# A change to a kernel

A Trainium2 kernel in raw Bass. Each change is traced through the code before it is run; then its result is given, and at the end why.

## The inputs

From the reference program:

~~~python
D_MODEL = 1024
BATCH = 1
SEQ = 512
DEPTH = 1
EPS = 1e-6
NEG_INF = -1e30
A_HEADS = 8
A_HEAD_DIM = 64
A_WIDTH = A_HEADS * A_HEAD_DIM
DILATED_PATTERNS = ((128, 1), (512, 4), (2048, 16))
A_BLOCK = 64
REL_BUCKETS = 32
REL_MAX_DISTANCE = 1024
B_HEADS = 8
B_Q_LORA = 256
B_KV_LORA = 128
B_QK_NOPE = 64
B_QK_ROPE = 32
B_V_DIM = 64
B_WIDTH = B_HEADS * B_V_DIM
ROPE_THETA = 10000.0
B_Q_BLOCK = 128
MIX_WIDTH = A_WIDTH + B_WIDTH
IN_PROJ_WIDTH = 3 * A_WIDTH + B_Q_LORA + B_KV_LORA + B_QK_ROPE
N_GROUPS = 4
EXPERTS_PER_GROUP = 8
N_EXPERTS = N_GROUPS * EXPERTS_PER_GROUP
TOP_K_IN_GROUP = 2
EXPERT_FF = 256
MOE_BLOCK = 128
HG_HEADS = 8
HG_DK = 128
HG_DV = D_MODEL // HG_HEADS
HG_DIM_K = HG_HEADS * HG_DK
HG_DIM_V = HG_HEADS * HG_DV
RET_HEADS = 4
RET_DK = 256
RET_DV = 256
RET_DIM_K = RET_HEADS * RET_DK
RET_DIM_V = RET_HEADS * RET_DV
ROPE_BASE = 10000.0
MAX_POS_OFFSET = 4096
CHUNK = 64
N_EXPERTS_2 = N_GROUPS * EXPERTS_PER_GROUP
TOP_K = 2
D_EXPERT = 512
def setup_inputs(seed=0):
    out = dict(first_inputs(seed))
    for name, value in second_inputs(seed + 1).items():
        if name != "x":
            out[name + "_2"] = value
    return out
def setup_inputs(seed=0):
    import zlib
    import numpy as np
    out = dict(_drawn_inputs(seed))
    spreads = {}
    factors = {'b_router_group': 4.236, 'b_router_expert': 5.145, 'b_group_2': 3.414}
    for name, (base, spread) in spreads.items():
        noise = np.random.default_rng([zlib.crc32(name.encode()), seed]).standard_normal(out[name].shape)
        drawn = base * np.exp(spread * noise) if base else spread * noise
        out[name] = __import__('jax').numpy.asarray(drawn.astype(out[name].dtype))
    for name, factor in factors.items():
        out[name] = (out[name] * factor).astype(out[name].dtype)
    return out
~~~

## The kernel

This version passes the check below. Parts that the changes do not touch are left out, as marked.

~~~python
from contextlib import ExitStack
import itertools
import numpy as np
import concourse.bass as bass
from concourse import mybir
F32 = mybir.dt.float32
I32 = mybir.dt.int32
ALU = mybir.AluOpType
ACT = mybir.ActivationFunctionType
AX_X = mybir.AxisListType.X
P = 128
SEQ = 512
NT = SEQ // P
D = 1024
KD = D // P
# ... lines 16 to 18 left out
NEG = -1.0e30
# ... lines 20 to 22 left out
REL_BUCKETS, REL_MAX = 32, 1024
B_HEADS, Q_LORA, KV_LORA, NOPE, ROPE, V_DIM = 8, 256, 128, 64, 32, 64
# ... lines 25 to 37 left out
GROUPS, PER_GROUP = 4, 8
EXPERTS = GROUPS * PER_GROUP
LOGITS = GROUPS + EXPERTS
SLOTS = 64
# ... lines 42 to 48 stand in the diff
PAIRS_ALL = PAIRS_MAIN + PAIRS_SPARE
BLOCK_PLACE = sorted([*range(EXPERTS), *DOUBLE])
LAST_BLOCK = [max(n for n, p in enumerate(BLOCK_PLACE) if p == q) for q in range(EXPERTS)]
STEPS = 2 * NT
# ... lines 53 to 56 left out
    def up(self, k=1):
        self.n += k
        return self.sem, k
# ... lines 60 to 67 left out
def bucket_table():
    rel = (SEQ - 1) - np.arange(2 * SEQ)
    half, exact = REL_BUCKETS // 2, REL_BUCKETS // 4
    n = np.abs(rel)
    large = exact + (np.log(np.maximum(n, 1) / exact) / np.log(REL_MAX / exact) * (half - exact)).astype(np.int32)
    bucket = np.where(rel > 0, half, 0) + np.where(n < exact, n, np.minimum(large, half - 1))
# ... lines 74 to 78 left out
def rope_tables():
    half = ROPE // 2
# ... lines 81 to 88 left out
def route_rows():
    e = np.arange(EXPERTS)
    place = np.arange(1, SLOTS + 1)
# ... lines 92 to 129 left out
def build(nc, A, out):
    ctx = ExitStack()
    with ctx:
# ... lines 133 to 136 left out
        bank = [ctx.enter_context(nc.psum_tensor(f"bank{b}", [P, 512], F32)) for b in range(8)]
        table_dram = nc.dram_tensor("bias_table_dram", (A_HEADS, 2 * SEQ), F32, kind="Internal").ap()
        ident = sb("ident", [P, P])
        xres = sb("xres", [P, NT, D])
        hT = sb("hT", [P, KD, SEQ])
# ... lines 142 to 197 left out
        ones = sb("ones", [P, P])
# ... lines 199 to 201 left out
        x_out, sixth_gu_in, sixth_down_in = sem("x_out"), sem("sixth_gu_in"), sem("sixth_down_in")
# ... lines 203 to 265 left out
        bn = sb("bn", [P, NT, 2, 6])
# ... lines 267 to 289 left out
        bias_in, spread, table_out = sem("bias_in"), sem("spread"), sem("table_out")
# ... lines 291 to 293 left out
        dve_own, act_own, pool_own = Count(sem("dve_own")), Count(sem("act_own")), Count(sem("pool_own"))
# ... lines 295 to 303 left out
        c_done, c_ready, c_root, cn_ready, ct_done, ct_ready = (
            sem(n) for n in ("c_done", "c_ready", "c_root", "cn_ready", "ct_done", "ct_ready"))
# ... lines 306 to 308 left out
        wo_done, x1_ready, final_out = sem("wo_done"), sem("x1_ready"), sem("final_out")
# ... lines 310 to 321 left out
        def attention_pe(pe):
            def project(p, c, part=0, parts=1):
                if c == 0:
                    pe.wait_ge(w_pair_in[p % 2], 48 * (p // 2) + 48)
                if p and part == 0:
                    pe.wait_ge((q_ready, k_ready, v_ready)[c], p)
                    if p == PAIRS - 1:
                        pe.wait_ge(c_ready, NT)
# ... lines 330 to 395 left out
            def latents(i):
# ... lines 397 to 401 left out
                else:
                    pe.wait_ge(c_ready, i - 1)
# ... lines 404 to 407 left out
            def turn_latents(c):
                wide = P if c < 3 else 96
                if c == 0:
                    pe.wait_ge(cn_ready, NT)
# ... lines 412 to 446 left out
            def sum_squares(branch):
# ... lines 448 to 453 left out
                pe.matmul(bank[7 - 2 * branch][:, :], ones[:, :], squares[:, 0, :], start=True, stop=True).then_inc(ssq_done, 1)
# ... lines 455 to 584 left out
        def attention_dve(dve):
# ... lines 586 to 629 left out
            def prepare_latents():
                dve.wait_ge(latent_in, 112)
                dve.wait_ge(c_ready, NT)
# ... lines 633 to 642 left out
                for i in range(NT):
                    dve.tensor_scalar(cn[:, i, 0:Q_LORA], ctok[:, i, 0:Q_LORA], stat[:, 2 * i:2 * i + 1], None, ALU.mult)
                    dve.tensor_scalar(cn[:, i, Q_LORA:3 * P], ctok[:, i, Q_LORA:3 * P], stat[:, 2 * i + 1:2 * i + 2], None,
                                      ALU.mult).then_inc(cn_ready, 1)
# ... lines 647 to 701 left out
        def attention_act(act):
            def queries(p):
                act.wait_ge(proj_done, 3 * p + 1)
                act.activation(qb[0:64, p % 2, 0, :], bank[6][0:64, :], ACT.Copy, scale=Q_SCALE[0])
                act.activation(qb[64:P, p % 2, 1, :], bank[6][64:P, :], ACT.Copy, scale=Q_SCALE[0]).then_inc(q_ready, 1)
            def queries_b(p, j):
                act.wait_ge(up_done, 3 * (p - PAIRS) + j + 1)
                act.activation(qbuf[BUFFER[p]][0:NOPE, j, :], bank[6 + j][0:NOPE, :], ACT.Copy, scale=Q_SCALE[1]).then_inc(q_ready, 1)
# ... lines 710 to 720 left out
            def values(p):
                act.wait_ge(proj_done, 3 * p + 3)
                act.activation(vA[:, :, p * P:(p + 1) * P], bank[5][:, :].rearrange("p (a b) -> p a b", a=NT),
                               ACT.Copy).then_inc(v_ready, 1)
# ... lines 725 to 731 left out
            def copy_turned(p, i):
# ... lines 733 to 736 left out
                act.activation(PT[:, 0, i % 2, :], bank[2][:, :], ACT.Copy).then_inc(pt_ready[0], 1)
            def outputs(p):
                act.wait_ge(av_done, NT * (p + 1))
                act.activation(outT[:, p, :], bank[4][:, :], ACT.Copy).then_inc(out_copied, 1)
            def latents(i):
                act.wait_ge(c_done, i + 1)
                act.activation(ctok[:, i, :], bank[6 + i % 2][:, 0:C_WIDTH], ACT.Copy).then_inc(c_ready, 1)
                act.wait_ge(c_ready, i + 1)
# ... lines 745 to 763 left out
            for p in range(LAST):
# ... lines 765 to 793 left out
                elif p == 2:
                    outputs(p)
                    for i in range(NT):
                        act.wait_ge(vb_done, i + 1)
                        act.activation(vB[:, i, :], bank[6 + i % 2][:, :], ACT.Copy).then_inc(vb_ready, 1)
# ... lines 799 to 814 left out
            for i in range(NT):
                act.wait_ge(x1_ready, 2 * i + 2)
# ... lines 817 to 848 left out
        def fold_act(act, s, i):
            for h in range(2):
                act.wait_ge(tr_done, (s * NT + i) * 2 + h + 1)
                act.activation(hT[:, 4 * h:4 * h + 4, i * P:(i + 1) * P],
                               bank[4 + (i % 2) * 2 + h][:, :].rearrange("p (a b) -> p a b", a=NT), ACT.Copy).then_inc(hT_ready, 1)
        def transposes_pe(pe, s, i, src, waits):
            waits(pe, i)
            for h in range(2):
                if i >= 2:
                    pe.wait_ge(hT_ready, (s * NT + i - 2) * 2 + h + 1)
                for k in range(4):
                    last = pe.transpose(bank[4 + (i % 2) * 2 + h][:, k * P:(k + 1) * P],
                                        src(i)[:, 4 * h + k:D:KD], ident[:, :])
# ... lines 862 to 867 left out
        SMALLS = P + ROUTE + (KD + 1) * LOGITS
        smalls_at = 19 * 1024 - SMALLS
        class Moe:
            def __init__(m, layer, ff, weights, smalls, pool_at):
                m.layer, m.ff, m.fc = layer, ff, ff // P
                m.w_gate, m.w_up, m.w_down = (A[w] for w in weights)
                m.before = smalls[:, 0:P]
# ... lines 875 to 877 left out
                m.r_key, m.r_gkey, m.r_start, m.r_limit, m.r_block, m.r_place = (
                    m.route[:, a:b] for a, b in itertools.pairwise(
                        (0, EXPERTS, LOGITS, LOGITS + BLOCKS, ROUTE - 2 * SLOTS - SPARE, ROUTE - 2 * SLOTS, ROUTE)))
                m.r_first = m.r_start[:, 0:EXPERTS]
                m.r_place = m.r_place.rearrange("p (a s) -> p a s", a=2)
                at = pool_at
                m.xg, at = cut(at, 2, D)
                m.xgT, at = cut(at, 2, KD, P)
                m.sg, at = cut(at, ff)
                m.h, at = cut(at, ff)
# ... lines 888 to 893 stand in the diff
                m.x_rows = m.yg[:, 0:NT, :] if layer == 1 else work[:, pool_at:pool_at + NT * D].rearrange("p (a n) -> p a n", a=NT)
                m.x_wide = m.x_rows.rearrange("p a (k q) -> p a q k", k=KD)
                m.both, m.start, m.room, m.last, m.top, m.ahead = (
                    m.h[:, a * EXPERTS:b * EXPERTS] for a, b in itertools.pairwise((0, 1, 2, 3, 5, 6, 8)))
                m.ahead = m.ahead.rearrange("p (a e) -> p a e", a=2)
                m.last = m.last.rearrange("p (a e) -> p a e", a=2)
                m.diag = m.xg[:, 0, :].rearrange("p (c i t) -> p c i t", c=2, i=NT)
                m.key, at = cut(at, NT, 2)
# ... lines 902 to 904 left out
                m.a1, at = cut(at, NT, EXPERTS)
                m.a2, at = cut(at, NT, EXPERTS)
                m.aa, at = cut(at, NT + 1, EXPERTS)
                m.me, at = cut(at, NT, EXPERTS)
                m.t1, at = cut(at, NT, EXPERTS)
                m.spot, _ = cut(at, 4, 2 * NT)
                m.goh, at = cut(at, NT, GROUPS)
                m.gt, at = cut(at, NT, GROUPS)
                m.ex, at = cut(at, NT, 5)
                m.mx, at = cut(at, 8, NT)
# ... lines 915 to 943 left out
                m.x_dram = nc.dram_tensor(f"x_rows{layer}", (SEQ, D), F32, kind="Internal").ap()
                m.y_dram = nc.dram_tensor(f"y_rows{layer}", (4 * SEQ, D // 2), F32, kind="Internal").ap()
                (m.xt_done, m.xt_ready, m.gu_done, m.sg_ready, m.h_ready, m.ht_done, m.ht_ready, m.d_done,
                 m.y_ready) = (sem(f"{n}_{layer}") for n in
                               "xt_done xt_ready gu_done sg_ready h_ready ht_done ht_ready d_done y_ready".split())
                m.xg_in = [sem(f"xg_in{i}_{layer}") for i in range(2)]
                m.y_out = [sem(f"y_out{i}") for i in range(2)] if layer == 1 else [y_out20, y_out21]
                m.gu_in = ((gains_in, 112), (bias_in, 32), (w_pair_in[0], 24 * PAIRS), (w_pair_in[1], 24 * PAIRS), (ident_in, 16), (sixth_gu_in, 0)) if layer == 1 else [
                    (hg_in[c], 16 * G_HEADS) for c in range(3)]
                m.down_in = [*((x_in[i], 16) for i in range(NT)), (gain_in, 16), (sixth_down_in, 0)] if layer == 1 else [
                    (hg_in[3], 16 * G_HEADS), (hg_in[4], 16 * G_HEADS), (ret_in[0], 16 * R_HEADS)]
                m.past = layer - 1
                m.r_done, m.route_done = (48, 64) if layer == 1 else (48 + 64 * GROUPS, 128)
            def slot(m, place):
                return place % m.n_slots, place // m.n_slots + 1
            def spare_slots(m, i, q, b):
                if m.layer == 1:
                    return tuple((2 - 2 * b + s, q - EXPERTS // 4 + 6 + b) for s in range(2))
                return (0, i - PAIRS_MAIN + 12), (1, i - PAIRS_MAIN + 12)
        moe1 = Moe(1, 256, ("w_gate", "w_up", "w_down"), stream[:, 22528:22528 + SMALLS], 0)
        moe1.gain = gains[:, 2, :]
        moe2 = Moe(2, 512, ("w1_2", "w3_2", "w2_2"), work[:, smalls_at:smalls_at + SMALLS], 0)
# ... lines 966 to 971 stand in the diff
                last = pe.matmul(bank[1][:, j * EXPERTS:end], ones[:, :],
                                 m.aa[:, 0:NT + 1 - j, :].rearrange("p a b -> p (a b)"), start=False, stop=j == NT)
            last.then_inc(rank_done, 1)
# ... lines 975 to 980 stand in the diff
                dve.wait_ge(*dve_own.now())
            def over(x, n):
                return x.unsqueeze(2).to_broadcast([P, NT, n])
            def rows(r, n):
                return r.unsqueeze(1).to_broadcast([P, NT, n])
            def first_of_equals(out, x, top, key, n, tmp):
                step(dve.tensor_reduce(top, x, AX_X, ALU.max))
                step(dve.tensor_tensor(tmp, x, over(top, n), ALU.is_equal))
                step(dve.tensor_tensor(tmp, tmp, rows(key, n), ALU.mult))
                step(dve.tensor_reduce(m.mx[:, 7, :], tmp, AX_X, ALU.max))
                step(dve.tensor_tensor(out, rows(key, n), over(m.mx[:, 7, :], n), ALU.is_equal))
            gl, el = m.lg[:, :, 0:GROUPS], m.lg[:, :, GROUPS:]
            dve.wait_ge(lg_done, m.past + 1)
            dve.wait_ge(r_in, m.r_done)
# ... lines 995 to 1023 stand in the diff
            for n in (1, 0):
                step(dve.tensor_reduce(m.top[:, n:n + 1], m.one[:, some], AX_X, ALU.max))
                step(dve.tensor_tensor(m.last[:, n, some], m.one[:, some],
                                       m.top[:, n:n + 1].to_broadcast([P, EXPERTS - FIXED]), ALU.is_equal))
                if n:
                    step(dve.scalar_tensor_tensor(m.one[:, some], m.last[:, n, some], NEG, m.one[:, some], ALU.mult, ALU.add))
# ... lines 1030 to 1032 left out
            step(dve.scalar_tensor_tensor(m.start, m.ove, -float(SLOTS), m.r_first, ALU.mult, ALU.add))
            for n, at in enumerate((DOUBLE[0], DOUBLE[1] - 1)):
                step(dve.tensor_scalar(m.ahead[:, n, :], m.start, float(at * SLOTS), 2.0 * SLOTS, ALU.is_ge, ALU.mult))
# ... lines 1036 to 1039 left out
            for n in range(2):
                step(dve.scalar_tensor_tensor(m.start, m.last[:, n, :], float((DOUBLE[n] + n) * SLOTS), m.start, ALU.mult, ALU.add))
            step(dve.tensor_scalar(m.room, m.both, float(SLOTS), float(SLOTS), ALU.mult, ALU.add))
            lim = BLOCKS_PER_EXPERT - 1
            step(dve.tensor_tensor(m.cmp, m.cnt.unsqueeze(2).to_broadcast([P, EXPERTS, lim]),
                                   m.r_limit.unsqueeze(1).to_broadcast([P, EXPERTS, lim]), ALU.is_gt))
            step(dve.tensor_reduce(m.nov, m.cmp, AX_X, ALU.add))
            step(dve.tensor_tensor(m.nov, m.nov, m.both, ALU.max))
            step(dve.tensor_tensor(m.nov, m.nov, m.both, ALU.subtract))
            step(dve.tensor_tensor_scan(m.ove, m.one, m.nov, 0.0, ALU.mult, ALU.add))
            step(dve.tensor_tensor(m.dif, m.ove, m.nov, ALU.subtract))
# ... lines 1051 to 1056 stand in the diff
            step(dve.tensor_tensor(m.t1, m.t1, rows(m.start, EXPERTS), ALU.add))
            for c, a in enumerate((m.a1, m.a2)):
                step(dve.tensor_tensor(m.me, m.t1, a, ALU.mult))
                step(dve.tensor_reduce(m.dest[:, c, :], m.me, AX_X, ALU.add))
        def lists_dve(dve, m):
            def step(ins):
                ins.then_inc(*dve_own.up())
                dve.wait_ge(*dve_own.now())
            def wide(x, *n):
                for _ in n[1:]:
                    x = x.unsqueeze(2)
                return x.unsqueeze(2).to_broadcast([P, 2 * NT, *n])
            dest = m.dest.rearrange("p a b -> p (a b)")
            spot, odd, start, turn = (m.spot[:, n, :] for n in range(4))
            step(dve.tensor_scalar(turn, dest, 0.5 / SLOTS, 0.25 / SLOTS - 0.5, ALU.mult, ALU.add))
            step(dve.tensor_scalar(turn, turn, ROUND, None, ALU.add))
            step(dve.tensor_scalar(turn, turn, -ROUND, None, ALU.add))
            step(dve.scalar_tensor_tensor(spot, turn, -2.0 * SLOTS, dest, ALU.mult, ALU.add))
            step(dve.tensor_scalar(odd, spot, float(SLOTS), None, ALU.is_ge))
            step(dve.scalar_tensor_tensor(spot, odd, -float(SLOTS), spot, ALU.mult, ALU.add))
            dve.tensor_tensor(start, dest, spot, ALU.subtract).then_inc(*dve_own.up())
            step(dve.tensor_scalar(turn, spot, -2.0, SLOTS - 1.0, ALU.mult, ALU.add))
            step(dve.tensor_tensor(turn, turn, odd, ALU.mult))
            step(dve.scalar_tensor_tensor(spot, spot, 1.0, turn, ALU.add, ALU.add))
            dve.tensor_tensor(m.at_place, wide(spot, 2, SLOTS), m.r_place[:, 0:1, :].unsqueeze(1).to_broadcast([P, 2 * NT, 2, SLOTS]),
                              ALU.is_equal).then_inc(*dve_own.up())
            step(dve.tensor_tensor(m.at_block, wide(start, BLOCKS), m.r_start.unsqueeze(1).to_broadcast([P, 2 * NT, BLOCKS]),
                                   ALU.is_equal))
            dve.tensor_tensor(m.at_block, m.at_block, wide(m.number, BLOCKS), ALU.mult).then_inc(spread, 1)
        def index_dve(dve, m):
            def step(ins):
                ins.then_inc(*dve_own.up())
                dve.wait_ge(*dve_own.now())
            entry = bank[7][:, 0:BLOCKS]
            dve.wait_ge(*after(numbered, m.past + 1))
            step(dve.tensor_scalar(m.second, entry, -0.5 - SEQ, -float(SEQ), ALU.is_ge, ALU.mult))
            for h in range(2):
                half = slice(h * 64, h * 64 + 64)
# ... lines 1095 to 1099 left out
            def step(ins):
                ins.then_inc(*dve_own.up())
                dve.wait_ge(*dve_own.now())
# ... lines 1103 to 1132 left out
        def clear_dve(dve, m):
# ... lines 1134 to 1137 left out
            dve.tensor_scalar(m.number, m.number, 2.0 * SEQ, None, ALU.subtract).then_inc(*dve_own.up())
# ... lines 1139 to 1154 left out
        def blocks_needed(eng, m):
            eng.wait_ge(routed, m.past + 1)
# ... lines 1157 to 1162 left out
        def experts_sp(sp, m, first_of=lambda p: p):
# ... lines 1164 to 1173 left out
            def listed_expert(n):
                sp.wait_ge(routed, m.past + 1)
                return sp.value_load(m.blk_i[0:1, bass.ds(n, 1)], min_val=0, max_val=EXPERTS - 1)
            def place(p):
# ... lines 1178 to 1194 left out
        def load_results(sp, m):
            rows = m.y_dram.rearrange("(c i p h) n -> i p c (h n)", c=2, i=NT, h=2)
            sp.wait_ge(y_landed, m.past + 1)
            for i in range(NT):
                sp.dma_start(m.yg[:, i::NT, :], rows[i]).then_inc(result_in[i][0], 16)
        def experts_pool(pool, m):
            def gather(i):
                pool.wait_ge(m.xt_done, i - 1)
# ... lines 1203 to 1209 left out
            pool.wait_ge(x_out, 16 * NT * (m.past + 1))
            pool.wait_ge(*after(first_in, m.past + 1))
# ... lines 1212 to 1216 left out
            pool.wait_ge(routed, m.past + 1)
# ... lines 1218 to 1234 left out
        def tokens_pe(pe, m, b):
            for k in range(KD):
                last = pe.transpose(bank[k // 4][:, k % 4 * P:(k % 4 + 1) * P], m.xg[:, b, k * P:(k + 1) * P], ident[:, :])
            last.then_inc(m.xt_done, 1)
        def spread_pe(pe, m):
# ... lines 1240 to 1249 stand in the diff
            for n in range(2 * NT):
                last = pe.matmul(bank[7][:, 0:BLOCKS], m.at_place[:, n].rearrange("p a s -> p (a s)"), m.at_block[:, n, :],
                                 start=n == 0, stop=n == 2 * NT - 1)
            last.then_inc(numbered[0], 1)
        def hidden_pe(pe, m, b, s, slot):
            mine, other = s * 64, 64 - s * 64
            for k in range(KD):
                tokens = m.xgT[:, b, k, s * SLOTS:(s + 1) * SLOTS]
# ... lines 1258 to 1260 left out
        def turn_both_pe(pe, m, i):
            pe.wait_ge(m.h_ready, i * 2 + 2)
            for c in range(m.fc):
                last = pe.transpose(bank[6][:, c * P:(c + 1) * P], m.h[:, c::m.fc], ident[:, :])
            last.then_inc(m.ht_done, 2)
        def turn_hidden_pe(pe, m, i, s):
            mine = slice(s * 64, s * 64 + 64)
            pe.wait_ge(m.h_ready, i * 2 + s + 1)
            for c in range(m.fc):
                last = pe.transpose(bank[6 + s][:, c * SLOTS:(c + 1) * SLOTS], m.h[mine, c::m.fc], ident[mine, mine])
            last.then_inc(m.ht_done, 1)
        def down_pe(pe, m, s, slot, chunks):
            for c in chunks:
                for half in range(2):
                    last = pe.matmul(bank[4 + s][half * 64:half * 64 + 64, :], m.hT[:, c, s * SLOTS:(s + 1) * SLOTS],
                                     m.wd[slot][:, c, half * 512:(half + 1) * 512], start=c == 0, stop=c == m.fc - 1)
            if c == m.fc - 1:
                last.then_inc(m.d_done, 1)
        def experts_pe(pe, m):
# ... lines 1280 to 1282 left out
            def hidden_of(i, b, s, place):
                slot, use = place
                pe.wait_ge(m.gu_in[slot][0], use * 32 + m.gu_in[slot][1])
                hidden_pe(pe, m, b, s, slot)
            def down_of(i, s, place, y_free, chunks=every):
                slot, use = place
# ... lines 1289 to 1294 left out
            def pair(i, b, slots, y_free, tokens, both=False):
                def hidden(s):
                    hidden_of(i, b, s, slots[s])
                def down(s, chunks):
                    down_of(i, s, slots[s], y_free, chunks)
                pe.wait_ge(m.xt_ready, i + 1)
                hidden(0)
                if both:
                    hidden(1)
# ... lines 1304 to 1312 stand in the diff
                    down(0, every[:mid])
                    turn_hidden_pe(pe, m, i, 1)
                    down(0, every[mid:])
                down(1, every)
# ... lines 1317 to 1352 left out
        def sums_pe(pe, m):
            half = lambda a, n: a[:, n * 512:(n + 1) * 512]
# ... lines 1355 to 1368 left out
        def last_norm_dve(dve, m, i):
            t = m.yg[:, i, :]
            dve.wait_ge(*after(summed, i + 1))
            for n in range(2):
                part = xres[:, i, n * 512:(n + 1) * 512]
                dve.scalar_tensor_tensor(part, part, ALPHA, bank[2 * i + n][:, :], ALU.mult, ALU.add,
                                         accum_out=bn[:, i, n, 0:1]).then_inc(half_out[0], 1)
            dve.wait_ge(*after(half_out, 2 * i + 2))
            dve.tensor_scalar(mv[:, i, 0:1], bn[:, i, 0, 0:1], bn[:, i, 1, 0:1], -1.0 / D, ALU.add, ALU.mult).then_inc(mean_ready[0], 1)
# ... lines 1378 to 1381 left out
        def experts_act(act, m):
            def gate_of(i, s, y_free):
# ... lines 1384 to 1387 left out
                act.activation(m.sg[mine:mine + 64, :], bank[2 + s][other:other + 64, 0:m.ff], ACT.Silu).then_inc(m.sg_ready, 1)
            def result(i, y_free):
# ... lines 1390 to 1392 left out
                act.activation(m.y[:, 0, :], bank[4][:, :], ACT.Copy).then_inc(m.y_ready, 1)
# ... lines 1394 to 1407 left out
        def tokens_dve(dve, m, i, b, first_bank=0):
            dve.wait_ge(m.xt_done, i + 1)
            for half in range(2):
                src = bank[first_bank + half][:, :].rearrange("p (k t) -> p k t", k=4)
                dst = m.xgT[:, b, 4 * half:4 * half + 4, :]
                if m.gain is None:
                    last = dve.tensor_copy(dst, src)
                else:
                    last = dve.tensor_tensor(dst, src, m.gain[:, 4 * half:4 * half + 4].unsqueeze(2).to_broadcast([P, 4, P]),
                                             ALU.mult)
            last.then_inc(m.xt_ready, 1)
        def experts_dve(dve, m, scale_rows=lambda: None):
            def gated(i, s, y_free):
# ... lines 1421 to 1424 left out
                dve.tensor_tensor(m.h[mine, :], bank[2 + s][mine, 0:m.ff], m.sg[mine, :], ALU.mult).then_inc(m.h_ready, 1)
# ... lines 1426 to 1443 left out
            def body(i, b):
# ... lines 1445 to 1450 left out
                tokens_dve(dve, m, i + 1, 1 - b)
                turned(i, 1)
                result(i, True)
            def ending(i, b):
# ... lines 1455 to 1457 left out
                tokens_dve(dve, m, i + 1, 1 - b)
# ... lines 1459 to 1465 left out
            def further(i, q, b):
                tokens_dve(dve, m, i, 1 - b)
                gated(i, 0, True)
                gated(i, 1, True)
# ... lines 1470 to 1478 stand in the diff
            turns(body, ending)
            spare(dve, blocks_needed(dve, m), further)
        def view(start, *dims):
# ... lines 1482 to 1492 left out
        def hg_proj(pe, x, c, part, parts, to=6):
            if part == 0:
                pe.wait_ge(hg_in[c], x * 16 + 16)
            if c < 4:
                n = KD // parts
                for k in range(part * n, part * n + n):
                    last = pe.matmul(bank[4 + c % 2][:, :], w_hg[:, c, k, :], hT[:, k, :], start=k == 0, stop=k == KD - 1)
            else:
                n = NT // parts
                for i in range(part * n, part * n + n):
                    for k in range(KD):
                        last = pe.matmul(bank[to][:, i * P:(i + 1) * P], hT[:, k, i * P:(i + 1) * P], w_hg[:, c, k, :],
# ... lines 1505 to 1507 left out
        def after(part, n):
            return part[0], part[1] + n
# ... lines 1510 to 1550 left out
        def hg_pe(pe):
# ... lines 1552 to 1558 left out
            def head(h, more):
# ... lines 1560 to 1619 left out
                pe.matmul(bank[2][:, :], ones[:, :], sqr, start=True, stop=True).then_inc(h_nm, 1)
# ... lines 1621 to 1623 left out
        def hg_act(act):
# ... lines 1625 to 1634 left out
            def values(b):
                act.activation(V, four_tiles(bank[b]), ACT.Copy).then_inc(h_V, 1)
# ... lines 1637 to 1645 left out
            def first_product(h, pair):
                act.wait_ge(*product_no(h, "AB"[pair] + "1"))
                act.activation(hg_out[pair][:, 0, 0:256], bank[HG_BANKS[pair][0]][:, 0:256], ACT.Copy).then_inc(h_first[0], 1)
            def level_keys(h, n):
# ... lines 1650 to 1655 left out
                act.activation(dst, both_keys(b), ACT.Copy).then_inc(h_keys, 1)
            def head(h, more):
# ... lines 1658 to 1661 left out
                act.activation(tiles_diag, four_tiles(bank[0]), ACT.Copy).then_inc(h_base, 1)
# ... lines 1663 to 1674 left out
                act.activation(pairs_off, bank[0][:, :].rearrange("p (a b t) -> p a b t", a=2, b=2), ACT.Copy).then_inc(h_far, 1)
                for back in range(2):
                    act.wait_ge(l_done, h * 11 + 10 + back)
                    act.activation(attnT[:, 2 * back:2 * back + 2, (1 - back) * 256:(2 - back) * 256],
                                   bank[1 + back][:, :].rearrange("p (a t) -> p a t", a=2), ACT.Copy).then_inc(h_far, 1)
# ... lines 1680 to 1692 left out
            def step(ins):
                ins.then_inc(*dve_own.up())
                dve.wait_ge(*dve_own.now())
# ... lines 1696 to 1721 left out
            def step(ins):
                ins.then_inc(*dve_own.up())
                dve.wait_ge(*dve_own.now())
# ... lines 1725 to 1734 left out
        def hg_dve(dve):
            dve.wait_ge(lb_in, 96)
            dve.tensor_tensor(head_row[:, 4, :], head_row[:, 5, :], head_row[:, 4, :], ALU.subtract).then_inc(lb_ready, 1)
# ... lines 1738 to 1795 left out
            def head(h, more, own, ahead=False):
# ... lines 1797 to 1842 left out
                dve.tensor_tensor(oTh[:, bass.ds(h, 1), :], sqr.unsqueeze(1), root.unsqueeze(1), ALU.mult).then_inc(h_fin, 1)
                if more:
                    gates(h + 1, joint[0][:, 1, :])
            with dve.Fori(0, G_HEADS - 2) as h:
                dve_own.loop(h, 4 + LEVELS)
                head(h, True, dve_own, True)
            dve_own.loop_end(G_HEADS - 2)
# ... lines 1850 to 1855 stand in the diff
            a, b = (((0, 1), (0, 0)), ((1, 1), (0, 1)), ((1, 1), None), ((1, 0), None))[n]
            if n >= 2:
                dve.wait_ge(*own.now())
            other = hT_part[b] if b else hT_sum[0 if n == 2 else 1]
            dve.tensor_tensor(hT_sum[(0, 2, 1, 3)[n]], hT_part[a], other, ALU.subtract).then_inc(*own.up())
        def branch_x_sum(dve, side, n, own):
# ... lines 1862 to 1864 left out
            dve.tensor_tensor(out, x, y, ALU.subtract).then_inc(*own.up())
# ... lines 1866 to 1871 left out
        def weight_sums(dve, w, sums, own):
            dve.tensor_tensor(sums[2], w(0, 0), w(1, 0), ALU.subtract).then_inc(*own.up())
# ... lines 1874 to 1876 left out
            dve.tensor_tensor(sums[1], sums[0], w(0, 0), ALU.subtract).then_inc(*own.up())
            dve.wait_ge(*own.now())
            dve.tensor_tensor(sums[3], w(0, 1), sums[1], ALU.subtract).then_inc(sums_of[0], 1)
# ... lines 1880 to 1883 left out
        def five_products(pe, w, sums, banks, t, third_free=None, part=hT_part, x_sum=hT_sum):
            one, two, three = (bank[b][:, 0:256] for b in banks)
# ... lines 1886 to 1901 left out
        def copy_first(act, banks, t, out):
            act.wait_ge(*after(part_done, t * 7 + 1))
            act.activation(out[:, 0, 0:256], bank[banks[0]][:, 0:256], ACT.Copy).then_inc(part_copied[0], 1)
# ... lines 1905 to 2030 left out
        def ret_dve(dve):
# ... lines 2032 to 2040 left out
            def rotate_joint(x, q, out, done, own):
# ... lines 2042 to 2048 left out
                dve.tensor_tensor(out[:, 0, :], out[:, 0, :], even, ALU.subtract).then_inc(*own.up())
# ... lines 2050 to 2154 left out
        def merge_dve(dve):
# ... lines 2156 to 2177 left out
                    dve.wait_ge(*dve_own.now())
                    dve.tensor_tensor(to, to, side, ALU.add).then_inc(m_ready, 1)
            for i in range(NT):
                for n in (2 * i, 2 * i + 1):
# ... lines 2182 to 2196 stand in the diff
            dve.tensor_scalar(stat[:, i:i + 1], mv[:, i, 1:2], LN_EPS, None, ALU.add).then_inc(var_ready, 1)
            dve.scalar_tensor_tensor(x, x, mv[:, i, 0:1], rows[0], ALU.subtract, ALU.mult).then_inc(*dve_own.up())
            root_tile_dve(dve, r, i)
            dve.scalar_tensor_tensor(x, x, stat[:, i:i + 1], rows[1], ALU.mult, ALU.add).then_inc(ln_ready, 1)
# ... lines 2201 to 2207 left out
        def out_pe(pe, m, s, src, w, norm_src, ready):
            def project(i):
                for h in range(2):
                    n = 2 * i + h
                    if n >= 4:
                        pe.wait_ge(x1_ready, 2 * NT * m.past + n - 3)
# ... lines 2214 to 2219 left out
            def logits(i):
                pe.wait_ge(hT_ready, (s * NT + i) * 2 + 2)
                if i == 0:
                    pe.wait_ge(r_in, m.r_done)
                    pe.wait_ge(x1_ready, 2 * NT * m.past + 5)
# ... lines 2225 to 2238 left out
        def _(sp):
            sp.dma_start(ident[:, :], A["c_ident"]).then_inc(ident_in, 16)
# ... lines 2241 to 2288 left out
            for n, r in ((0, "w_router_group"), (GROUPS, "w_router_expert")):
                cols = A[r].shape[1]
                sp.dma_start(moe1.w_r[:, :, n:n + cols], A[r].rearrange("(p k) n -> p k n", k=KD)).then_inc(r_in, 16)
            sp.dma_start(moe1.b_r, A["b_router"].partition_broadcast(P).rearrange("p a n -> p (a n)")).then_inc(r_in, 16)
            sp.dma_start(moe1.before, A["c_before"]).then_inc(route_in, 16)
            sp.dma_start(moe1.route, A["c_route"]).then_inc(route_in, 16)
# ... lines 2295 to 2301 left out
            for i in range(NT):
                sp.wait_ge(normed, NT + i + 1)
                sp.dma_start(moe1.x_dram[i * P:(i + 1) * P, :], moe1.x_rows[:, i, :]).then_inc(x_out, 16)
            for e in (2, 3):
                load_expert(sp, moe1, e, e)
            load_gate_up(sp, moe1, 4, 4)
            sp.wait_ge(lg_done, 1)
            load_down(sp, moe1, 4, 4)
            load_down(sp, moe1, 5, 5)
# ... lines 2311 to 2315 left out
            def load_decay(h):
                sp.dma_start(decay.unsqueeze(1), A["c_decay"][bass.ds(h, 1)].rearrange("a p n -> p a n")).then_inc(decay_in, 16)
# ... lines 2318 to 2326 left out
            sp.dma_start(head_row[:, 4:6, :].rearrange("p a h -> p (a h)"), col(A["hg_lb_logits_2"]),
                         allow_slow_non_contiguous=True).then_inc(lb_in, 16)
            sp.dma_start(rates[:, :], A["c_rates"]).then_inc(lb_in, 16)
# ... lines 2330 to 2336 stand in the diff
            for c in range(5):
                load_hg(0, c)
            sp.wait_ge(mixed, NT)
            sp.dma_start(sinr.bitcast(I32), A["positions_2"].partition_broadcast(P).rearrange("p a n -> p (a n)")).then_inc(lb_in, 16)
# ... lines 2341 to 2352 left out
            sp.dma_start(moe2.before, A["c_before"]).then_inc(route_in, 16)
            sp.dma_start(moe2.route[:, LOGITS:], A["c_route"][:, LOGITS:]).then_inc(route_in, 16)
            sp.wait_ge(shift_ready, 1)
            turned = [sp.value_load(turn_i[0:1, g:g + 1], min_val=0, max_val=GROUPS - 1) for g in range(GROUPS)]
            sp.dma_start(moe2.route[:, 0:EXPERTS], A["c_keys"][:, bass.ds(turned[0] * PER_GROUP, EXPERTS)]).then_inc(route_in, 16)
            sp.dma_start(moe2.route[:, EXPERTS:LOGITS], A["c_keys"][:, bass.ds(turned[0] + 2 * EXPERTS, GROUPS)]).then_inc(route_in, 16)
            group_cols = A["w_group_2"].rearrange("(p k) n -> p k n", k=KD)
            expert_cols = A["w_router_2"].rearrange("(p k) n -> p k n", k=KD)
            for g, t in enumerate(turned):
                there = GROUPS + g * PER_GROUP
# ... lines 2363 to 2366 left out
                sp.dma_start(moe2.b_r[:, there:there + PER_GROUP], bias_rows[:, bass.ds(t * PER_GROUP + GROUPS, PER_GROUP)]).then_inc(r_in, 16)
# ... lines 2368 to 2403 left out
            for i in range(NT):
                sp.wait_ge(*after(x_laid, i + 1))
                sp.dma_start(moe2.x_dram[i * P:(i + 1) * P, :], moe2.x_rows[:, i, :]).then_inc(x_out, 16)
# ... lines 2407 to 2444 left out
        def _(act):
# ... lines 2446 to 2456 left out
            for i in range(NT):
                act.wait_ge(mixed, i + 1)
                act.activation(moe1.xg[:, 0, :], xres[:, i, :], ACT.Square, accum_out=stat[:, i:i + 1]).then_inc(*act_own.up())
# ... lines 2460 to 2467 left out
            for i in range(NT):
                root_tile_act(act, 5, i)
                act.wait_ge(ln_ready, i + 1)
                act.activation(moe2.x_wide[:, i], xres[:, i, :].rearrange("p (q k) -> p q k", k=KD), ACT.Copy).then_inc(x_laid[0], 1)
# ... lines 2472 to 2479 left out
        def _(dve):
            dve.memset(relb[REL_BUCKETS:REL_BUCKETS + 1, :], 1.0).then_inc(fills_ready, 1)
            dve.memset(zeros[:, :], 0.0).then_inc(fills_ready, 1)
            dve.memset(ones[:, :], 1.0).then_inc(fills_ready, 1)
# ... lines 2484 to 2500 left out
            for half in range(2):
                dve.wait_ge(table_mm, 1)
                dve.tensor_copy(table[:, half * SEQ:(half + 1) * SEQ], bank[half][0:A_HEADS, :]).then_inc(table_ready, 1)
# ... lines 2504 to 2506 left out
            for i in range(NT):
                for n in (2 * i, 2 * i + 1):
                    dve.wait_ge(wo_done, n + 1)
                    half = xres[:, i, (n % 2) * 512:(n % 2 + 1) * 512]
                    dve.tensor_tensor(half, half, bank[out_bank[i][n % 2]][:, :], ALU.add).then_inc(x1_ready, 1)
# ... lines 2512 to 2566 left out
    up = arrays.pop("w_q_up").reshape(Q_LORA, B_HEADS, NOPE + ROPE)
# ... lines 2568 to 2578 left out
~~~

## The check

Each version is built for the chip and then run in the instruction-level simulator with its race detector on. The run must end, and the outputs must be finite and agree with the reference within bounds. A version can fail by a data race, a semaphore race, a deadlock, NaN or inf, wrong values, a read of memory that it has not written, or a refusal by the build. The simulator fills memory that was never written with NaN and refuses most reads of bytes that still belong to an earlier tile.

## Change 1, to the kernel above

~~~diff
--- before.py
+++ after.py
@@ -42,7 +42,7 @@
 BLOCKS_PER_EXPERT = -(-SEQ // SLOTS)
 MOST_SPARE = 2 * SEQ // (SLOTS + 1)
 SPARE = MOST_SPARE + MOST_SPARE % 2
-FIXED, DOUBLE = 7, (10, 21)
+FIXED, DOUBLE = 8, (10, 21)
 BLOCKS = EXPERTS + 2 + SPARE
 ROWS = BLOCKS * SLOTS
 PAIRS_MAIN, PAIRS_SPARE = EXPERTS // 2 + 1, SPARE // 2
@@ -888,6 +888,7 @@
                 m.hT, at = cut(at, m.fc, P)
                 m.y, at = cut(at, 2, D // 2)
                 m.place = m.y[:, 0, :].rearrange("p (i a s) -> p i a s", i=NT, a=2)
+                m.first_rows = (m.xg[:, 0, 0:512], m.xg[:, 0, 512:]) if layer == 1 else (m.sg, m.hT.rearrange("p a b -> p (a b)"))
                 m.at_place = m.xg[:, 0, :].rearrange("p (n a s) -> p n a s", n=2 * NT, a=2)
                 m.at_block = m.xg[:, 1, 0:2 * NT * BLOCKS].rearrange("p (n b) -> p n b", n=2 * NT)
                 m.yg, at = cut(at, 2 * NT, D)
@@ -966,6 +967,11 @@
         moe2.gain = None
         def route_pe(pe, m):
             pe.wait_ge(picked, 2 * m.past + 1)
+            two = bank[1][:, 256:256 + 2 * NT].rearrange("p (a e) -> p a e", e=2)
+            pe.matmul(two, m.before, m.aa[:, 0:NT, 0:2], start=True, stop=False)
+            for j in range(1, NT):
+                last = pe.matmul(two[:, j:, :], ones[:, :], m.aa[:, 0:NT - j, 0:2], start=False, stop=j == NT - 1)
+            last.then_inc(rank_done, 1)
             end = (NT + 1) * EXPERTS
             pe.matmul(bank[1][:, 0:end], m.before, m.aa.rearrange("p a b -> p (a b)"), start=True, stop=False)
             for j in range(1, NT + 1):
@@ -975,6 +981,9 @@
         def route_act(act, m):
             act.wait_ge(picked, 2 * m.past + 2)
             act.activation(m.ex[:, :, :], m.ex[:, :, :], ACT.Exp).then_inc(exp_out, 1)
+            for h in range(2):
+                act.wait_ge(*after(first_rows, 2 * m.past + h + 1))
+                act.activation(m.first_rows[h], bank[6 + h][:, :], ACT.Copy).then_inc(first_laid[0], 1)
         def route_dve(dve, m):
             def step(ins):
                 ins.then_inc(*dve_own.up())
@@ -995,29 +1004,29 @@
             step(dve.tensor_tensor(m.lg[:, :, :], bank[0][:, 0:NT * LOGITS].rearrange("p (a b) -> p a b", a=NT),
                                    rows(m.b_r, LOGITS), ALU.add))
             first_of_equals(m.goh, gl, m.mx[:, 0, :], m.r_gkey, GROUPS, m.gt)
-            step(dve.tensor_tensor(m.ex[:, :, 0:GROUPS], gl, over(m.mx[:, 0, :], GROUPS), ALU.subtract))
             step(dve.tensor_scalar(m.gt, m.goh, -NEG, NEG, ALU.mult, ALU.add))
             four = lambda x: x.rearrange("p a (g e) -> p a g e", g=GROUPS)
             wide = lambda x: x.unsqueeze(3).to_broadcast([P, NT, GROUPS, PER_GROUP])
-            step(dve.tensor_tensor(four(m.me), four(el), wide(m.goh), ALU.mult))
-            step(dve.tensor_tensor(four(m.me), four(m.me), wide(m.gt), ALU.add))
+            step(dve.tensor_tensor(four(m.me), four(el), wide(m.gt), ALU.add))
             first_of_equals(m.a1, m.me, m.mx[:, 1, :], m.r_key, EXPERTS, m.t1)
-            step(dve.tensor_scalar(m.t1, m.a1, 2 * NEG, None, ALU.mult))
-            step(dve.tensor_tensor(m.me, m.me, m.t1, ALU.add))
+            step(dve.scalar_tensor_tensor(m.me, m.a1, 2 * NEG, m.me, ALU.mult, ALU.add))
             first_of_equals(m.a2, m.me, m.mx[:, 2, :], m.r_key, EXPERTS, m.t1)
             dve.tensor_tensor(m.aa[:, 0:NT, :], m.a1, m.a2, ALU.add).then_inc(picked, 1)
+            step(dve.tensor_tensor(m.ex[:, :, 0:GROUPS], gl, over(m.mx[:, 0, :], GROUPS), ALU.subtract))
             dve.tensor_tensor(m.ex[:, :, GROUPS], m.mx[:, 2, :], m.mx[:, 1, :], ALU.subtract).then_inc(picked, 1)
+            dve.wait_ge(rank_done, 2 * m.past + 1)
+            rank = bank[1][:, 0:NT * EXPERTS].rearrange("p (a b) -> p a b", a=NT)
+            two = bank[1][:, 256:256 + 2 * NT].rearrange("p (a e) -> p a e", e=2)
+            step(dve.scalar_tensor_tensor(m.key, two, 1.0, m.aa[:, 0:NT, 0:2], ALU.add, ALU.mult))
+            dve.tensor_tensor(m.place, m.key.unsqueeze(3).to_broadcast([P, NT, 2, SLOTS]),
+                              m.r_place.unsqueeze(1).to_broadcast([P, NT, 2, SLOTS]), ALU.is_equal).then_inc(spread, 1)
             dve.wait_ge(exp_out, m.past + 1)
             step(dve.tensor_reduce(m.mx[:, 3, :], m.ex[:, :, 0:GROUPS], AX_X, ALU.add))
             step(dve.tensor_scalar(m.mx[:, 4, :], m.ex[:, :, GROUPS], 1.0, None, ALU.add))
             step(dve.tensor_tensor(m.mx[:, 3, :], m.mx[:, 3, :], m.mx[:, 4, :], ALU.mult))
             step(dve.reciprocal(m.gate[:, 0, :], m.mx[:, 3, :]))
             step(dve.tensor_tensor(m.gate[:, 1, :], m.gate[:, 0, :], m.ex[:, :, GROUPS], ALU.mult))
-            dve.wait_ge(rank_done, m.past + 1)
-            rank = bank[1][:, 0:NT * EXPERTS].rearrange("p (a b) -> p a b", a=NT)
-            step(dve.scalar_tensor_tensor(m.key, rank[:, :, 0:2], 1.0, m.aa[:, 0:NT, 0:2], ALU.add, ALU.mult))
-            dve.tensor_tensor(m.place, m.key.unsqueeze(3).to_broadcast([P, NT, 2, SLOTS]),
-                              m.r_place.unsqueeze(1).to_broadcast([P, NT, 2, SLOTS]), ALU.is_equal).then_inc(spread, 1)
+            dve.wait_ge(rank_done, 2 * m.past + 2)
             step(dve.tensor_copy(m.cnt, bank[1][:, NT * EXPERTS:(NT + 1) * EXPERTS]))
             some = slice(FIXED, EXPERTS)
             step(dve.scalar_tensor_tensor(m.one[:, some], m.cnt[:, some], float(SLOTS), m.r_key[:, some], ALU.mult, ALU.add))
@@ -1051,6 +1060,9 @@
             step(dve.tensor_scalar(m.dif, m.dif, float(SLOTS), float((BLOCKS - SPARE) * SLOTS), ALU.mult, ALU.add))
             step(dve.tensor_tensor(m.dif, m.dif, m.start, ALU.subtract))
             step(dve.tensor_tensor(m.dif, m.dif, m.room, ALU.subtract))
+            if m.layer == 2:
+                dve.wait_ge(x_out, 32 * NT)
+            tokens_dve(dve, m, 0, 0, 4)
             step(dve.tensor_tensor(m.t1, rank, rows(m.room, EXPERTS), ALU.is_ge))
             step(dve.tensor_tensor(m.t1, m.t1, rows(m.dif, EXPERTS), ALU.mult))
             step(dve.tensor_tensor(m.t1, m.t1, rank, ALU.add))
@@ -1240,10 +1252,15 @@
             pe.wait_ge(spread, 2 * m.past + 1)
             if m.layer == 2:
                 pe.wait_ge(*after(x_laid, NT))
-            for k in range(KD):
+            for h in range(2):
                 for i in range(NT):
-                    last = pe.matmul(bank[6 + k // 4][:, k % 4 * P:(k % 4 + 1) * P], m.x_rows[:, i, k * P:(k + 1) * P],
-                                     m.place[:, i].rearrange("p a s -> p (a s)"), start=i == 0, stop=i == NT - 1)
+                    last = pe.matmul(bank[6 + h][:, :], m.place[:, i].rearrange("p a s -> p (a s)"),
+                                     m.x_rows[:, i, h * 512:(h + 1) * 512], start=i == 0, stop=i == NT - 1)
+                last.then_inc(first_rows[0], 1)
+            for h in range(2):
+                pe.wait_ge(*after(first_laid, 2 * m.past + h + 1))
+                for k in range(4):
+                    last = pe.transpose(bank[4 + h][:, k * P:(k + 1) * P], m.first_rows[h][:, k * P:(k + 1) * P], ident[:, :])
             last.then_inc(m.xt_done, 1)
         def list_pe(pe, m):
             pe.wait_ge(spread, 2 * m.past + 2)
@@ -1304,9 +1321,9 @@
                     turn_both_pe(pe, m, i)
                     down(0, every)
                 else:
+                    hidden(1)
                     if not y_free:
                         list_pe(pe, m)
-                    hidden(1)
                     turn_hidden_pe(pe, m, i, 0)
                     if y_free:
                         tokens()
@@ -1470,9 +1487,6 @@
                 dve.wait_ge(m.ht_done, i * 2 + 2)
                 dve.tensor_copy(m.hT, bank[6][:, 0:m.ff].rearrange("p (c t) -> p c t", c=m.fc)).then_inc(m.ht_ready, 2)
                 result(i, True)
-            if m.layer == 2:
-                dve.wait_ge(x_out, 32 * NT)
-            tokens_dve(dve, m, 0, 0, 6)
             lists_dve(dve, m)
             order_dve(dve, m)
             scale_rows()
@@ -1850,6 +1864,7 @@
             head(G_HEADS - 2, True, dve_own)
             head(G_HEADS - 1, False, dve_own)
         part_done, part_copied, part_added, sums_of = (s_done, 64), (exp_done, 64), (biased, 64), (pt_ready_dve, NT * 2 * PAIRS)
+        first_rows, first_laid = (c_ready, NT), (cn_ready, NT)
         numbered, first_in, x_laid = (table_mm, 1), (table_ready, 2), (c_root, 1)
         result_in = [(toep_in[0], 16 * PAIRS), (toep_in[1], 16 * PAIRS), (latent_in, 112), (result_in3, 0)]
         def hT_sums(dve, n, own):
@@ -2182,15 +2197,14 @@
                     dve.wait_ge(wo_done, 2 * NT + n + 1)
                     half = xres[:, i, (n % 2) * 512:(n % 2 + 1) * 512]
                     dve.scalar_tensor_tensor(half, half, ALPHA, bank[n % 4][:, :], ALU.mult, ALU.add).then_inc(x1_ready, 1)
-                dve.wait_ge(x1_ready, 2 * NT + 2 * i + 2)
+                    dve.wait_ge(x1_ready, 2 * NT + n + 1)
+                    dve.bn_stats(bn[:, i, n % 2, :], half).then_inc(*dve_own.up())
                 if i == 0:
                     dve.wait_ge(ln_in, 32)
                 layer_norm_tile(dve, 5, i, ln_row)
             fold_dve(dve, 3, NT - 1, None)
         def layer_norm_tile(dve, r, i, rows):
             x = xres[:, i, :]
-            for h in range(2):
-                dve.bn_stats(bn[:, i, h, :], x[:, h * 512:(h + 1) * 512]).then_inc(*dve_own.up())
             dve.wait_ge(*dve_own.now())
             dve.bn_aggr(mv[:, i, :], bn[:, i, :, :]).then_inc(*dve_own.up())
             dve.wait_ge(*dve_own.now())
@@ -2330,7 +2344,7 @@
             bias_rows = A["b_route_2"].partition_broadcast(P).rearrange("p a n -> p (a n)")
             sp.dma_start(group_bias[:, :], bias_rows[:, 0:GROUPS]).then_inc(lb_in, 16)
             sp.wait_ge(x_out, 16 * NT)
-            sp.wait_ge(moe1.xt_done, 1)
+            sp.wait_ge(*after(first_rows, 2))
             load_gate_up(sp, moe1, 5, 5)
             experts_sp(sp, moe1)
             load_results(sp, moe1)
~~~

### Trace

1. The diff, in order.
 - `FIXED` goes from 7 to 8, which moves `some` to columns 8:32.
 - `m.first_rows` is added: two halves of `xg[:, 0]` in layer 1, `sg` and `hT` in layer 2.
 - `route_pe` gains a group into `bank[1][:, 256:264]` with its own `rank_done` increment.
 - `route_act` copies banks 6 and 7 into `first_rows`.
 - `route_dve` simplifies the masking, moves the `ex` subtraction, and reads `two` after `rank_done` 1 and `rank` after 2.
 - `tokens_dve` moves into `route_dve` with banks 4 and 5.
 - `spread_pe` produces token rows in banks 6 and 7, then transposes them into banks 4 and 5.
 - `hidden(1)` moves before `list_pe`.
 - `first_rows` and `first_laid` name `c_ready` and `cn_ready` beyond NT.
 - `bn_stats` moves into the merge loop.
 - SP waits on `first_rows` instead of `xt_done`.

2. `FIXED`. The visible elementwise instructions use `some` on both source and destination, 24 columns each, and `to_broadcast([P, EXPERTS - FIXED])` is also 24. Both `DOUBLE` places, 10 and 21, remain above the fixed range. The fill of columns 0:8 and the fixed loads are in left-out lines, so no fault is established here.

3. Is `first_rows` free storage? Layer 1 uses `xg[:, 0]`. ACT earlier writes Square scratch there, on the same engine. `at_place` uses it later, in `lists_dve`, after `tokens_dve` has waited on `xt_done` 1. That increment rides on the last PE transpose, and PE matmuls complete in order, so both halves have been read. Layer 2 has `x_rows` at 0:4096, exactly under `xg` (0:2048) and `xgT` (2048:4096). `sg` is 4096:4608, `h` is 4608:5120 and `hT` is 5120:5632. The copies therefore do not overwrite `x_rows`. Both destinations hold 512 elements.

4. Arithmetic of the early rank. `before` over `aa[:, 0:4, 0:2]` writes eight columns. At j=1, `two[:, 1:, :]` has six columns and takes `aa[:, 0:3, 0:2]`; j=3 has two columns, takes tile 0 and carries stop. Tile 3 receives tiles 0, 1 and 2, as the full rank does. The first matmul covers all eight columns, so every later one accumulates. Afterwards the 160-column group starts with `start=True`. The Trainium skill's PSUM page states that this clears bits over the bank and leaves unwritten bytes intact, so the finished values at 256:264 survive. The sum itself is sound.

5. Is the read of those eight columns separated from PE's next writes? The producer does `last.then_inc(rank_done, 1)` and then at once
 `pe.matmul(bank[1][:, 0:end], m.before, ...)`
 with `end` = 160, followed by j=1..4, also into bank 1. No wait stands between them. DVE does `dve.wait_ge(rank_done, 2 * m.past + 1)`, then the first key instruction reads `two`, in `bank[1][:, 256:264]`.
 In layer 1 the wait passes at 1, and the second increment, to 2, comes only from the last of the five wide matmuls. At value 1 PE is free to be in any of those five while DVE reads. Columns 256:264 and 0:160 are disjoint bytes, but both lie in the same 2 KiB bank and both touch all 128 partitions. The PSUM page says a TensorE write and a VectorE read on one bank and quadrant collide even at disjoint columns, and that the hardware does not arbitrate.

6. Could timing or another edge order them? PE's wide group needs only `aa`, already covered by `picked` 1. DVE's work before the read is the four-element `ex` subtraction, its self-wait, and the small difference that increments `picked` again. PE's first group has four narrow matmuls; the second has widths 160, 128, 96, 64 and 32. Nothing sends PE back to wait for the key, and DVE does not wait for `rank_done` 2 until after `place` and the gate arithmetic. `spread` cannot order it: PE waits on `spread` only after issuing the wide group. Layer 2 repeats this with values 3 and 4. The suspicion stands as an unordered bank conflict.

7. Group masking. `goh` is 0 or 1, so `gt` is -1e30 or 0. Adding `gt` to `el` leaves the chosen group exact and sinks the others. The first choice then loses 2e30, below all others, and stays finite in fp32. `mx[:, 0]` is preserved by the two expert selections, which use entries 1, 2 and 7. The moved `ex` is complete at its self-wait before the second `picked` increment.

8. New row product. Stationary `place[:, i]` is 128 tokens by 128 slots and moving `x_rows` is 128 by 512, giving slots by features over a full bank. Four accumulations cover the tokens. ACT copies bank 6 after the first increment while PE writes bank 7, so those banks differ. The transposes wait for each copy and place feature block 4h+k in `bank[4 + h]`, matching `tokens_dve(..., 4)`. Earlier hT uses of banks 4 to 7 are read before `hT_ready`, which `logits` waits on.

9. Semaphore reuse. `c_ready` reaches 4 in attention, then 5 and 6 in layer 1, 7 and 8 in layer 2. `after(first_rows, 2*past+h+1)` gives exactly 5, 6, 7, 8. `first_laid` follows the same numbers on `cn_ready`. SP's wait for 6 covers all of PE's layer-1 reads of `x_rows` before `load_gate_up` for slot 5. No early value satisfies these waits.

10. Moved `tokens_dve` and `hidden(1)`. Layer 2 still waits for `x_out` 128 before writing `xgT` over `x_rows`, and SP's stores depend on `x_laid`, not on routing. ACT can copy first rows because `spread` is incremented before DVE waits for `exp_out`. `hidden(1)` uses banks 2 and 3 and needs weights and `xt_ready`, while `list_pe` uses bank 7. The printed lines form no cycle.

11. Normalization. Each `bn_stats` now follows a wait for its own `x1_ready` number, `2*NT+n+1`, and `layer_norm_tile` still waits for both own increments before aggregation. That hunk closes.

12. The earliest finding is the bank-1 overlap in layer-1 routing. It needs no rare data and recurs in layer 2, while the other traced hunks close on their lines. The forecast is a PSUM bank conflict reported as a data race, with remaining doubt only about whether disjoint columns are reported on the run's timing.

Verdict before the run: it fails with a data race (chance of passing: 21 in 100).

### Result

The version failed with a data race.

~~~text
PsumBankConflict: PSUM bank conflict (core 0): DVE READ(bank1) and the earlier PE WRITE(bank1) both use PSUM bank 1, partitions 0-31, and nothing orders them: the earlier instruction is PE instruction #1041 and engine DVE is only synchronized with PE instructions through #1036.
Prior Instruction I-3375 :  PE Matmult out=[dt.float32@bank1_set+128:[[512, 128], [1, 32]]] in=[dt.float32@work_set+14496:[[19456, 128], [1, 32]], dt.float32@ones_set:[[128, 128], [1, 128]]] start_tensor_calc=False stop_tensor_calc=True tile_size=(128, 128) tile_position=(0, 0)  update:S[rank_done]++1
Current Instruction I-10381 : DVE TensorScalarPtr wait:S[rank_done]>=1 out=[dt.float32@work_set+14080:[[19456, 128], [1, 8]]] in=[dt.float32@bank1_set+256:[[512, 128], [1, 8]], 1, dt.float32@work_set+14496:[[19456, 128], [32, 4], [1, 2]]] op0=AluOpType.add reverse0=False op1=AluOpType.mult reverse1=False apply_transpose=False is_tensor_scalar_addr=False is_scalar_tensor_tensor=True is_tensor_tensor_scan=False negate_second_output=False  update:S[dve_own]++1
~~~

## Trying a fix

Step 5 found this: DVE's read of `bank1_set+256` waits `rank_done`>=1, which covers PE only through #1036, while #1041, the `[1, 32]` write at `bank1_set+128`, is the last wide matmul. The early sums need another bank; bank 0's logits were read before `picked`.

~~~diff
--- before.py
+++ after.py
@@ -968,5 +968,5 @@
         def route_pe(pe, m):
             pe.wait_ge(picked, 2 * m.past + 1)
-            two = bank[1][:, 256:256 + 2 * NT].rearrange("p (a e) -> p a e", e=2)
+            two = bank[0][:, 256:256 + 2 * NT].rearrange("p (a e) -> p a e", e=2)
             pe.matmul(two, m.before, m.aa[:, 0:NT, 0:2], start=True, stop=False)
             for j in range(1, NT):
@@ -1017,5 +1017,5 @@
             dve.wait_ge(rank_done, 2 * m.past + 1)
             rank = bank[1][:, 0:NT * EXPERTS].rearrange("p (a b) -> p a b", a=NT)
-            two = bank[1][:, 256:256 + 2 * NT].rearrange("p (a e) -> p a e", e=2)
+            two = bank[0][:, 256:256 + 2 * NT].rearrange("p (a e) -> p a e", e=2)
             step(dve.scalar_tensor_tensor(m.key, two, 1.0, m.aa[:, 0:NT, 0:2], ALU.add, ALU.mult))
             dve.tensor_tensor(m.place, m.key.unsqueeze(3).to_broadcast([P, NT, 2, SLOTS]),
~~~

The wide group now writes bank 1 while DVE reads bank 0. PE reaches bank 0 only after `picked`, behind the self-waited read of the logits, and the next printed writer, `tokens_pe`, likely follows `routed`. No count or SBUF size changes. The main risk is a second fault that the first hid: storage in left-out lines that the earlier `tokens_dve` overwrites, or the fill behind `FIXED` = 8. Chance of passing: 80 in 100.

The patched version passed the check.

The pass confirms that the early sums no longer share a bank with a write that DVE's wait does not cover, in either layer; the version was not run on a chip. It cures the fault by placement: no wait is added, and no overlap or part of the change is given up. That `tokens_pe` follows `routed` was a guess at left-out lines.

## Why change 1 failed

The deciding rule comes from the message and from the Trainium skill's PSUM page: two engines on one bank and 32-partition quadrant need an order, whatever the columns. Before the change, `rank_done` rose only after the last wide matmul, and DVE read bank 1 after that wait, when PE had no write of that group left there.

A run on a chip can go wrong: the page reports wrong read data and status 1004 when such accesses coincide. Whether they coincide here is not run.

The trace in hindsight. The forecast was right, and step 5 decided it.

One detail in step 6 is false: "the four-element `ex` subtraction". `m.ex[:, :, 0:GROUPS]` is 4 tiles by 4 groups, 16 elements per partition; the verdict does not rest on it. Step 10 says that `hidden(1)` uses banks 2 and 3, but the printed readers of the hidden products take only `bank[2 + s]`, which is bank 3 for `s` = 1; its conclusion that `list_pe` uses a different bank stands. Step 3 says that ACT writes the Square scratch in `xg[:, 0]` "earlier"; where that loop stands against layer 1's routing depends on left-out lines, so the printed code does not support the word.

The result settles step 12's doubt: disjoint columns are reported. The trace named no second fault, and the run of the patched version showed none. Step 2 left the fill and the fixed loads open on left-out lines, and that pass settles them for the simulator only.

To carry over. When a PE accumulation is split so that another engine can start on an early part, check whether PE's next matmuls write the same PSUM bank and quadrants before that read is done; disjoint columns do not separate them.
